# A change to a kernel

A Trainium2 kernel in raw Bass. Each change is traced through the code before it is run; then its result is given, and at the end why.

## The inputs

From the reference program:

~~~python
D_MODEL = 1024
BATCH = 1
SEQ = 256
DEPTH = 2
HEAD_DIM = 64
MLA_HEADS = 8
MLA_Q_RANK = 192
MLA_KV_RANK = 128
MLA_NOPE = 64
MLA_ROPE = 32
MLA_V = 64
ROPE_THETA = 10000.0
FOX_HEADS = 8
DSA_HEADS = 8
IDX_HEADS = 8
IDX_DIM = 32
DSA_MAX_TOPK = 256
N_BRANCH = 3
BRANCH_WIDTH = MLA_HEADS * MLA_V
D_FF = 2816
CONV_WIDTH = 3
Q_BLOCK = 128
LN_EPS = 1e-5
RMS_EPS = 1e-6
DEEPNORM_ALPHA = (2 * DEPTH) ** 0.25
DEEPNORM_BETA = (8 * DEPTH) ** -0.25
SPLIT_SIZES = (
    MLA_Q_RANK, MLA_KV_RANK, MLA_ROPE,
    FOX_HEADS * HEAD_DIM, FOX_HEADS * HEAD_DIM, FOX_HEADS * HEAD_DIM, FOX_HEADS,
    DSA_HEADS * HEAD_DIM, HEAD_DIM, HEAD_DIM,
    IDX_HEADS * IDX_DIM, IDX_DIM, IDX_HEADS,
    N_BRANCH * D_MODEL,
)
D_IN = sum(SPLIT_SIZES)
kernel_name = 'hybrid_mla_fox_dsa_deepnorm'
_drawn_inputs = setup_inputs
def setup_inputs(seed: int = 0) -> dict:
    key = jax.random.key(seed)
    ks = jax.random.split(key, 20)
    f32 = jnp.float32
    nrm = lambda k, shape, scale: jax.random.normal(k, shape, f32) * scale
    x = nrm(ks[0], (BATCH, SEQ, D_MODEL), 1.0)
    start = jax.random.randint(ks[1], (BATCH, 1), 0, 1024, dtype=jnp.int32)
    positions = start + jnp.arange(SEQ, dtype=jnp.int32)[None, :]
    w_in = nrm(ks[2], (DEPTH, D_MODEL, D_IN), D_MODEL ** -0.5)
    b_gate = nrm(ks[3], (DEPTH, N_BRANCH, D_MODEL), 0.02)
    b_forget = 1.0 + 3.0 * jax.random.uniform(ks[4], (DEPTH, FOX_HEADS), f32)
    mla_q_norm = 1.0 + nrm(ks[5], (DEPTH, MLA_Q_RANK), 0.02)
    mla_kv_norm = 1.0 + nrm(ks[6], (DEPTH, MLA_KV_RANK), 0.02)
    mla_w_uq = nrm(ks[7], (DEPTH, MLA_Q_RANK, MLA_HEADS * (MLA_NOPE + MLA_ROPE)), MLA_Q_RANK ** -0.5)
    mla_w_ukv = nrm(ks[8], (DEPTH, MLA_KV_RANK, MLA_HEADS * (MLA_NOPE + MLA_V)), MLA_KV_RANK ** -0.5)
    w_branch = nrm(ks[9], (DEPTH, N_BRANCH, BRANCH_WIDTH, D_MODEL), DEEPNORM_BETA * BRANCH_WIDTH ** -0.5)
    w_out = nrm(ks[10], (DEPTH, D_MODEL, D_MODEL), DEEPNORM_BETA * D_MODEL ** -0.5)
    ln1_g = 1.0 + nrm(ks[11], (DEPTH, D_MODEL), 0.02)
    ln1_b = nrm(ks[12], (DEPTH, D_MODEL), 0.02)
    ffn_w_up = nrm(ks[13], (DEPTH, D_MODEL, 2 * D_FF), D_MODEL ** -0.5)
    ffn_conv_w = nrm(ks[14], (DEPTH, CONV_WIDTH, D_FF), CONV_WIDTH ** -0.5)
    ffn_conv_b = nrm(ks[15], (DEPTH, D_FF), 0.02)
    ffn_w_down = nrm(ks[16], (DEPTH, D_FF, D_MODEL), DEEPNORM_BETA * D_FF ** -0.5)
    ln2_g = 1.0 + nrm(ks[17], (DEPTH, D_MODEL), 0.02)
    ln2_b = nrm(ks[18], (DEPTH, D_MODEL), 0.02)
    return {'x': x, 'positions': positions, 'w_in': w_in, 'b_gate': b_gate, 'b_forget': b_forget,
            'mla_q_norm': mla_q_norm, 'mla_kv_norm': mla_kv_norm, 'mla_w_uq': mla_w_uq, 'mla_w_ukv': mla_w_ukv,
            'w_branch': w_branch, 'w_out': w_out, 'ln1_g': ln1_g, 'ln1_b': ln1_b,
            'ffn_w_up': ffn_w_up, 'ffn_conv_w': ffn_conv_w, 'ffn_conv_b': ffn_conv_b, 'ffn_w_down': ffn_w_down,
            'ln2_g': ln2_g, 'ln2_b': ln2_b}
def setup_inputs(seed=0):
    import zlib
    import numpy as np
    out = dict(_drawn_inputs(seed))
    spreads = {}
    factors = {'b_gate': 8.0, 'mla_q_norm': 8.0, 'mla_kv_norm': 8.0, 'ffn_conv_b': 8.0}
    for name, (base, spread) in spreads.items():
        noise = np.random.default_rng([zlib.crc32(name.encode()), seed]).standard_normal(out[name].shape)
        drawn = base * np.exp(spread * noise) if base else spread * noise
        out[name] = __import__('jax').numpy.asarray(drawn.astype(out[name].dtype))
    for name, factor in factors.items():
        out[name] = (out[name] * factor).astype(out[name].dtype)
    return out
~~~

## The kernel

This version passes the check below. Parts that the changes do not touch are left out, as marked.

~~~python
from contextlib import ExitStack
import numpy as np
import concourse.bass as bass
from concourse import mybir
F32 = mybir.dt.float32
# ... lines 6 to 11 stand in the diff
P = 128
T = 256
NT = T // P
DM = 1024
KD = DM // P
H = 8
NB = 3
HD = 64
ROPE = 32
# ... lines 21 to 38 left out
ZW = Z_IW + IH
PANEL = 2048
A_AT, FV_AT, FQ_AT, UQ_AT, FK_AT, KEYS_AT, IQ_AT, UKV_AT, SQ_AT = 0, 2, 4, 6, 7, 9, 10, 11, 12
GATE_AT = 14
BR_AT = GATE_AT + NB * KD // 2
# ... lines 44 to 50 left out
NHI, NLO = 4, 6
EARLY = (A_AT, A_AT + 1)
FIRST_SHIFT = 32
SKEWED = 4
UP_BY_TOKEN = 3
MASKED = 1e30
LOWEST = -3.0e38
TAKEN = -3.3e38
SLOTS = NB * H
PAIRS = SLOTS // 2
FOX, MLA, DSA = 0, 1, 2
# ... lines 62 to 67 stand in the diff
B_FEAT = (6, 7)
B_NOPE, B_ROPE = (0, 1), 2
B_VALUES = (2, 3)
B_TURNED_Q, B_TURNED_K = 5, 4
B_CUM = 4
B_INDEX = (0, 1, 2, 3)
B_PROJ = (4, 5, 7)
B_R = ((2, 3), (0, 1))
# ... lines 76 to 81 left out
FEATURE_NO = {p: sum(n for q, n in FEATURES if q < p) for p, _ in FEATURES}
FEATURE_TILES = sum(n for _, n in FEATURES)
BY_DVE = {FK_AT, FK_AT + 1, KEYS_AT}
PER = dict(
    weights_hi=NP, weights_lo=NP, panel_used=NP, first_hi=3, first_lo=3, third_hi=1, third_lo=1,
    x_ready_0=4, x_ready_1=4, x_turned=4 * NT, x_hi_ready=4 * NT, x_lo_ready=4 * NT,
    vectors_turned=1, vectors_ready=1, gate_bias_ready=1,
    tokens_product=2, tokens_even_ready=2, tokens_odd_ready=2,
    feature_product=7, features_by_act=10, features_by_dve=5,
    latent_squares=1, latent_rms=1, latents_normed=1, latents_turned=1, latents_scaled=1, latents_hi=1, latents_lo=1,
    mla_q_product=1, mla_q_ready=NT, rotations_ready=1, queries_rotated=1, rotated=1, mla_kv_product=2,
    mla_kv_even_ready=2, mla_kv_odd_ready=2,
    forget_logits_ready=1, forget_logs_ready=1, log_forgets_ready=1, decay_product=1, decay_ready=1,
    decay_masked=1,
# ... lines 96 to 102 stand in the diff
    residual_product=4, variances_ready=2 * NT, deviations_ready=2 * NT, up_tokens_product=UP_BY_TOKEN, up_tokens_ready=NT * UP_BY_TOKEN, up_turned=UP_BY_TOKEN,
    conv_first_tap=FT, conv_ready=FT, gelu_ready=FT, hidden_ready=FT, hidden_hi_ready=FT, hidden_lo_ready=FT,
)
def build_program(nc, x, positions, w_in, b_gate, b_forget, q_norm, kv_norm, w_uq, w_ukv, w_branch, w_out,
                  ln1_g, ln1_b, w_up, conv_w, conv_b, w_down, ln2_g, ln2_b, out):
    ctx = ExitStack()
    with ctx:
        def sb(name, shape, dt=F32):
            return ctx.enter_context(nc.sbuf_tensor(name, shape, dt))
        def sem(name):
            return ctx.enter_context(nc.semaphore(name))
# ... lines 114 to 162 left out
        s_gate_ready = sem("gate_ready")
        s_query_rope_turned = sem("query_rope_turned")
        s_key_rope_turned = sem("key_rope_turned")
        s_query_rope_ready = sem("query_rope_ready")
        s_key_rope_ready = sem("key_rope_ready")
        s_key_ropes_ready = sem("key_ropes_ready")
        s_scores_ready = sem("scores_ready")
        s_maxima_ready = sem("maxima_ready")
# ... lines 171 to 176 stand in the diff
        s_outputs_hi_ready = sem("outputs_hi_ready")
        s_outputs_lo_ready = sem("outputs_lo_ready")
        s_proj_product = sem("proj_product")
        s_proj_gated = sem("proj_gated")
        s_merged_added = sem("merged_added")
        s_merged_hi_ready = sem("merged_hi_ready")
        s_merged_lo_ready = sem("merged_lo_ready")
        s_residual_product = sem("residual_product")
# ... lines 185 to 195 left out
        loaded = [ctx.enter_context(nc.semaphore(f"w_loaded{i}")) for i in range(NLO + len(EARLY))]
        s_in = ctx.enter_context(nc.semaphore("inputs_loaded"))
        s_first_in = ctx.enter_context(nc.semaphore("first_quarter_loaded"))
# ... lines 199 to 208 left out
        def at(name, l, count):
            return l * PER[name] + count
# ... lines 211 to 229 left out
        ps = ctx.enter_context(nc.psum_tensor("ps", [P, 8, 512], F32))
        with ExitStack() as over:
            raw = over.enter_context(nc.sbuf_tensor("raw", [P, NLO, PANEL], F32))
        w_lo = sb("w_lo", [P, NLO, PANEL], F32R)
        w_hi = sb("w_hi", [P, NHI, PANEL], F32R)
        x_tok = sb("x_tok", [P, NT, DM])
        sb("beside_x", [P, PADS[0]])
        xt_hi = sb("xt_hi", [P, KD, T], F32R)
# ... lines 238 to 253 left out
        with ExitStack() as over:
            over.enter_context(nc.sbuf_tensor("beside_early", [P, 48], F32))
            early_hi = over.enter_context(nc.sbuf_tensor("early_hi", [P, 2, 4 * ZW], F32R))
# ... lines 257 to 262 left out
        def sized(stack):
            return lambda name, shape, dt=F32: stack.enter_context(nc.sbuf_tensor(name, shape, dt))
        with ExitStack() as att:
            sa = sized(att)
            z1 = sa("z1", [P, NT, ZW])
            gates_early = sa("gates_early", [P, SLOTS // 2, T])
            with ExitStack() as over:
                so = sized(over)
                rel_first = so("rel_first", [P, 4, T])
                rel_second = so("rel_second", [P, 4, 2 * T])
            gates_late = sa("gates_late", [P, SLOTS // 2, T])
            with ExitStack() as over:
# ... lines 275 to 281 stand in the diff
            with ExitStack() as over:
                so = sized(over)
                mg_hi = so("mg_hi", [P, KD, T], F32R)
                mg_lo = so("mg_lo", [P, KD, T], F32R)
            qm_t = sa("qm_t", [P, H, T])
            km_t = sa("km_t", [P, H, T])
            v_tok = sa("v_tok", [P, NT, H * HD])
            sa("beside_last", [P, PADS[3]])
            with ExitStack() as over:
                so = sized(over)
                ot_hi_last = so("ot_hi_last", [P, 4, T], F32R)
                ot_lo_last = so("ot_lo_last", [P, 4, T], F32R)
# ... lines 294 to 297 left out
            with ExitStack() as over:
                so = sized(over)
                pts_odd = so("pts_odd", [P, 2, 3 * P])
# ... lines 301 to 310 left out
            with ExitStack() as lat:
                sl = sized(lat)
# ... lines 313 to 315 left out
                with ExitStack() as over:
                    so = sized(over)
                    c_f = so("c_f", [P, 3, T])
                    cn = so("cn", [P, NT, QR + KVR])
# ... lines 320 to 323 left out
            with ExitStack() as heads:
                sh = sized(heads)
                prob = sh("prob", [P, 2, 2, 3 * P])
# ... lines 327 to 331 left out
        with ExitStack() as ffn:
            sf = sized(ffn)
# ... lines 334 to 349 left out
            with ExitStack() as over:
                early_raw = over.enter_context(nc.sbuf_tensor("early_raw", [P, 2, 4 * ZW], F32))
            early_lo = sf("early_lo", [P, 2, 4 * ZW], F32R)
        with ExitStack() as start:
            ss = sized(start)
# ... lines 355 to 362 left out
        SPAN = (slice(0, P), slice(P, 3 * P))
# ... lines 364 to 373 left out
        def panel_raw(l, p):
            if is_early(l, p):
                return early_raw[:, p - A_AT, :]
            return raw[:, slot_of(l, p, NLO), FIRST_SHIFT if p in EARLY else 0:]
        def panel_lo(l, p):
            if is_early(l, p):
                return early_lo[:, p - A_AT, :]
            return w_lo[:, slot_of(l, p, NLO), FIRST_SHIFT if p in EARLY else 0:]
        def panel_hi(l, p):
            if is_early(l, p):
                return early_hi[:, p - A_AT, :]
            return w_hi[:, slot_of(l, p, NHI), FIRST_SHIFT if p in EARLY else 0:]
        def turned(i):
            return pts_odd if i % 2 else pts_even
# ... lines 388 to 392 left out
        def column(w, c0, f):
            return w[:, c0 + f:c0 + f + 1] if isinstance(f, int) else w[:, bass.ds(f + c0, 1)]
        def tile_at(w, f):
            return w[:, f, :] if isinstance(f, int) else w[:, bass.ds(f, 1), :].rearrange("p a t -> p (a t)")
        def gate_at(u):
            half = gates_early if u < SLOTS // 2 else gates_late
            return half[:, u % (SLOTS // 2), :]
        def split_behind(l, p):
# ... lines 401 to 411 stand in the diff
            k = KD // 2
            return ((slice(None), slice(k * half, k * half + k), slice(P * t, P * t + P)),
                    ps[:, B_X[t][half], :].rearrange("p (k t) -> p k t", t=P))
        def by_head(w, n):
            return w.rearrange("p (h n) -> p h n", n=n)
        def plain_psum(a):
            return ps[HD * a:HD * a + HD, B_NOPE[0]:B_NOPE[1] + 1, :].rearrange("p b (j t) -> p (b j) t", j=2)
        def plain(w, a):
# ... lines 420 to 431 left out
        def loaded_count(l, p):
            return 16 * sum(loads(*divmod(g, NP)) for g in range(l * NP + p + 1)
                            if slot_of(*divmod(g, NP), NLO) == slot_of(l, p, NLO))
# ... lines 435 to 439 left out
        def halves(l, p):
# ... lines 441 to 474 left out
            if p < BR_AT:
                return cut(w_in, 0, KD, C_GATE + T * (p - GATE_AT), 256)
# ... lines 477 to 489 left out
        def first_panel(half):
            panel, rows, to = view(panel_raw(0, A_AT), 4, ZW), 256 * half, 0
            pieces = []
            for c, n in TOK_COLS:
                pieces.append((panel[:, 2 * half:2 * half + 2, to:to + n], weight_rows(w_in, 0, rows, 256, c, n)))
                to += n
            return pieces
# ... lines 497 to 506 left out
                return [(P, slice(0, H * QK)), (QR - P, slice(H * QK, 2 * H * QK))]
            if p == UKV_AT:
                return [(P, slice(0, 1024))]
            if p >= DOWN_AT:
                return [(P, slice(0, 512 * DOWN_K[(p - DOWN_AT) % len(DOWN_K)]))]
            return [(P, slice(0, PANEL))]
        block = ctx.enter_context(nc.Block())
        @block.sync
        def _(sp):
# ... lines 516 to 525 stand in the diff
            load_x(1, 0)
            load_x(0, 1)
            load_x(1, 1)
            big, more, values_in = halves(0, 1)[:3]
            sp.dma_start(*big).then_inc(s_third_in, 16)
            sp.dma_start(*values_in).then_inc(s_third_in, 16)
            sp.dma_start(*more).then_inc(loaded[slot_of(0, 1, NLO)], 16)
            for l in range(DEPTH):
                for p in range(NP):
                    if used_before(l, p, NLO):
# ... lines 536 to 541 stand in the diff
                    if t == 0:
                        sp.wait_ge(s_x_ready_0, normed(DEPTH, 0, half))
                    else:
                        sp.wait_ge(s_x_ready_1, normed(DEPTH, 0, half))
                    sp.dma_start(out[0, P * t:P * t + P, cols], x_tok[:, t, cols]).then_inc(s_out, 16)
            sp.wait_ge(s_out, 16 * 2 * NT)
        @block.tensor
        def _(pe):
            def product(dst, a_hi, a_lo, b_hi, b_lo, first, last):
                pe.matmul(dst, a_hi, b_hi, start=first, stop=False)
# ... lines 552 to 556 left out
            def token_half(l, p, t, k_of, nk, ncol, lhs, dst, first, last):
                whi, wlo = view(panel_hi(l, p), nk, ncol), view(panel_lo(l, p), nk, ncol)
                tok = slice(P * t, P * t + P)
                for k in range(nk):
                    ins = product(dst, lhs[0][:, k_of + k, tok], lhs[1][:, k_of + k, tok], whi[:, k, :], wlo[:, k, :],
                                  first and k == 0, last and k == nk - 1)
                return ins
            def by_token(l, p, k_of, nk, ncol, lhs, banks, first, last):
                pe.wait_ge(s_weights_lo, at("weights_lo", l, p + 1))
                for t in range(NT):
                    yield t, token_half(l, p, t, k_of, nk, ncol, lhs, ps[:, banks[t], 0:ncol], first, last)
            def one_token_first(l, panels, lhs, turn):
                for t in range(NT):
                    for n, (p, c, k_of, nk, first, last) in enumerate(panels):
# ... lines 571 to 578 left out
                        else:
                            ins = token_half(l, p, t, k_of, nk, 512, lhs, ps[:, B_R[c][t], :], first,
# ... lines 581 to 598 left out
            def keep_clock_up(bank, n):
                for _ in range(n):
# ... lines 601 to 617 left out
            def first_token_panel():
                whi, wlo = view(panel_hi(0, A_AT), 4, ZW), view(panel_lo(0, A_AT), 4, ZW)
                for t in range(NT):
                    pe.wait_ge(s_x_lo_ready, t + 1)
                    for k in range(4):
# ... lines 623 to 633 left out
                        ins = product(ps[:, B_TOK[0][t], 0:ZW], xt_hi[:, k, tok], xt_lo[:, k, tok], whi[:, k, :], wlo[:, k, :],
                                      k == 0, False)
                ins.then_inc(s_panel_used, 1)
            def second_token_panel():
                whi, wlo = view(panel_hi(0, A_AT + 1), 4, ZW), view(panel_lo(0, A_AT + 1), 4, ZW)
                for k in range(4):
# ... lines 640 to 643 left out
                    for t in range(NT):
# ... lines 645 to 647 left out
                        ins = product(ps[:, B_TOK[0][t], 0:ZW], xt_hi[:, 4 + k, tok], xt_lo[:, 4 + k, tok], whi[:, k, :],
# ... lines 649 to 652 left out
            def token_panel(l, chunk, half):
                if chunk == 0:
                    pe.wait_ge(s_x_lo_ready, at("x_lo_ready", l, 4))
                first, ncol = ((A_AT, ZW), (FV_AT, H * HD))[chunk]
                for t, ins in by_token(l, first + half, 4 * half, 4, ncol, (xt_hi, xt_lo), B_TOK[chunk], half == 0, half == 1):
# ... lines 658 to 660 left out
            def token_panel_half(l, t, chunk, half):
                first, ncol = ((A_AT, ZW), (FV_AT, H * HD))[chunk]
                if t == 0:
                    pe.wait_ge(s_weights_lo, at("weights_lo", l, first + half + 1))
                pe.wait_ge(s_x_lo_ready, at("x_lo_ready", l, 2 * t + half + 1))
                ins = token_half(l, first + half, t, 4 * half, 4, ncol, (xt_hi, xt_lo), ps[:, B_TOK[chunk][t], 0:ncol],
# ... lines 667 to 678 left out
            def feature_panel(l, p):
# ... lines 680 to 683 left out
                for i in range(n):
# ... lines 685 to 687 left out
                    for k in range(KD):
                        ins = product(feature_psum(p, i), whi[:, k, cols], wlo[:, k, cols], xt_hi[:, k, :], xt_lo[:, k, :],
# ... lines 690 to 737 left out
            def gate_tile(l, s):
                p = GATE_AT + s // 2
# ... lines 740 to 747 left out
                for k in range(KD):
                    ins = product(ps[:, B_GATE[s % 2], 0:T], whi[:, k, cols], wlo[:, k, cols],
                                  xt_hi[:, k, :], xt_lo[:, k, :], k == 0, k == KD - 1)
# ... lines 751 to 788 left out
            def scores(l, i):
# ... lines 790 to 799 left out
                        if b == MLA:
                            q, k = qm_t[0:QK, 2 * j + a, :], km_t[0:QK, 2 * j + a, :]
                        elif b == FOX:
                            q, k = spread_rows(fq_t, a)[:, j, :], spread_rows(fk_t, a)[:, j, :]
                        else:
                            q, k = spread_rows(sq_t, a)[:, j, :], spread_rows(sk_t, a)
                        ins = pe.matmul(ps[:, B_S[a], SPAN[t]], q[:, P * t:P * t + P], k[:, 0:P * (t + 1)],
                                        start=True, stop=True)
# ... lines 808 to 823 stand in the diff
                    b, j = divmod(i, 4)
                    dst = ps[:, B_O, T * (i % 2):T * (i % 2) + T]
                    for c, cols in ((0, slice(0, T)), (1, slice(T, 3 * P))):
                        for a in range(2):
                            h = 2 * j + a
                            if b == DSA:
                                v = z1[:, c, Z_SV:Z_SV + HD]
                            else:
                                v = (fv, v_tok)[b][:, c, HD * h:HD * h + HD]
                            ins = pe.matmul(dst[HD * a:HD * a + HD, P * c:T], v, turned(i)[:, a, cols], start=c == 0, stop=c == 1)
                ins.then_inc(s_pairs_output, 1)
            def branch_panel(l, q, tiles=range(4)):
# ... lines 836 to 839 left out
                for jj in tiles:
                    u = 8 * n + 4 * c + jj
                    if u < 2:
                        pe.wait_ge(s_gate_ready, at("gate_ready", l, SLOTS - 1 + u))
# ... lines 844 to 853 left out
            def ffn_up(l, f):
# ... lines 855 to 858 left out
                for i in range(2):
                    for k in range(KD):
                        cols = slice(P * i, P * i + P)
                        ins = product(ps[:, B_UP[f % len(B_UP)], T * i:T * i + T], whi[:, k, cols], wlo[:, k, cols],
                                      xt_hi[:, k, :], xt_lo[:, k, :], k == 0, k == KD - 1)
                ins.then_inc(s_panel_used, 1)
            def up_by_token(l, t, f, turn):
# ... lines 866 to 871 left out
                for k in range(KD):
# ... lines 873 to 876 left out
                    ins = product(ps[:, B_UP_TOK[f], 0:2 * P], xt_hi[:, k, tok], xt_lo[:, k, tok], whi[:, k, :], wlo[:, k, :],
# ... lines 878 to 880 left out
                else:
                    ins.then_inc(s_panel_used, 1)
                if turn:
                    turn_x(l, 1, 1, (1,))
            def turn_up(l, f):
                pe.wait_ge(s_up_tokens_ready, at("up_tokens_ready", l, UP_BY_TOKEN + f + 1))
                for i in range(2):
                    for t in range(NT):
# ... lines 889 to 898 stand in the diff
                    keep_clock_up(B_X[1][1], 8)
                    turn_x(l, 0, 0, (0,))
                    keep_clock_up(B_X[1][1], 20)
                    first_token_panel()
                    second_token_panel()
                    token_panel(l, 1, 0)
                    token_panel(l, 1, 1)
                    turn_vectors(l)
# ... lines 907 to 931 left out
                feature_panel(l, SQ_AT)
                index_logits(l, 0)
                feature_panel(l, SQ_AT + 1)
                index_logits(l, 1)
                for s in range(LAST_SLOT + 1):
                    if s < SLOTS:
                        gate_tile(l, s)
                    if SLOTS <= s:
# ... lines 940 to 954 stand in the diff
                    branch_panel(l, q)
                one_token_first(l, [(OUT_AT + i, i % 2, 4 * (i // 2), 4, i < 2, i >= 2) for i in range(4)], (mg_hi, mg_lo), 2)
                for f in range(UP_BY_TOKEN):
                    up_by_token(l, 0, f, f == UP_BY_TOKEN - 1)
                for f in range(UP_BY_TOKEN):
                    up_by_token(l, 1, f, False)
                turn_up(l, 0)
                turn_up(l, 1)
# ... lines 963 to 967 left out
                for c in range(2):
                    for g in range(ng if c == 0 else ng - SKEWED):
                        k0, nk = sum(DOWN_K[:g]), DOWN_K[g]
                        if c == 0:
                            pe.wait_ge(s_hidden_lo_ready, at("hidden_lo_ready", l, k0 + nk))
                        for t, ins in by_token(l, DOWN_AT + ng * c + g, k0, nk, 512, (ht_hi, ht_lo), B_R[c],
                                               g == 0, g == ng - 1):
                            if g == ng - 1 and t == 0:
                                ins.then_inc(s_residual_product, 1)
# ... lines 977 to 983 stand in the diff
                if l == DEPTH:
                    return
                act.wait_ge(loaded[slot_of(l, p, NLO)], loaded_count(l, p))
                if used_before(l, p, NHI):
                    act.wait_ge(s_panel_used, used_before(l, p, NHI))
                for n, cols in panel_extents(p):
                    ins = act.activation(panel_hi(l, p)[0:n, cols], panel_raw(l, p)[0:n, cols], ACT.Copy)
                ins.then_inc(s_weights_hi, 1)
            def x_hi(l, j, t, parts=range(2)):
                for half in parts:
                    act.wait_ge(s_x_turned, at("x_turned", l, x_order(l, j, t, half) + 1))
                    dst, src = x_half(t, half)
                    act.activation(xt_hi[dst], src, ACT.Copy).then_inc(s_x_hi_ready, 1)
# ... lines 997 to 1000 left out
            def features_out(l, p):
                dst, scale, at0 = {FQ_AT: (fq_t, -HD ** -0.5, 0), FQ_AT + 1: (fq_t, -HD ** -0.5, 2), IQ_AT: (iq_t, 1.0, 0),
                                   SQ_AT: (sq_t, -HD ** -0.5, 0), SQ_AT + 1: (sq_t, -HD ** -0.5, 2)}[p]
                first = {FQ_AT: 1, FQ_AT + 1: 2, IQ_AT: 5, SQ_AT: 6, SQ_AT + 1: 7}[p]
                for i in range(2):
                    if i == 0:
                        act.wait_ge(s_feature_product, at("feature_product", l, first))
# ... lines 1008 to 1031 left out
            def gate(l, s):
                if s % 2 == 1:
                    act.wait_ge(s_panel_used, at("panel_used", l, GATE_AT + s // 2 + 1))
# ... lines 1035 to 1038 left out
            def query_rope_out(l):
                act.wait_ge(s_query_rope_turned, at("query_rope_turned", l, 1))
                for r in range(4):
                    src = ps[ROPE * r:ROPE * r + ROPE, B_TURNED_Q, :].rearrange("p (g t) -> p g t", g=2)
                    ins = act.activation(qm_t[HD:QK, r:H:4, :], src, ACT.Copy)
                ins.then_inc(s_query_rope_ready, 1)
            def key_rope_out(l):
                act.wait_ge(s_key_rope_turned, at("key_rope_turned", l, 1))
                act.activation(km_t[HD:QK, 0, :], ps[0:ROPE, B_TURNED_K, 0:T], ACT.Copy).then_inc(s_key_rope_ready, 1)
            def softmax_exp(l, i, a):
                act.wait_ge(s_maxima_ready, at("maxima_ready", l, 2 * i + a + 1))
                for t in range(NT):
                    p = prob[:, i % 2, a, SPAN[t]]
                    ins = act.activation(p, p, ACT.Exp, scale=-1.0, bias=least[:, i % 2, a, t:t + 1],
# ... lines 1053 to 1059 stand in the diff
                act.activation(two_outputs(g)[0], ps[:, B_O, :].rearrange("p (i t) -> p i t", i=2),
                               ACT.Copy).then_inc(s_outputs_hi_ready, 1)
            def merged_hi(l, j):
                act.wait_ge(s_merged_added, at("merged_added", l, (NB - 2) * KD + j + 1))
                act.activation(mg_hi[:, j, :], merged[:, j, :], ACT.Copy, scale=0.5).then_inc(s_merged_hi_ready, 1)
            def deviation(l, j, t):
                act.wait_ge(s_variances_ready, at("variances_ready", l, NT * j + t + 1))
                act.activation(dev[:, t:t + 1], mv[:, t, 1:2], ACT.Sqrt, bias=eps[:, 0:1]).then_inc(s_deviations_ready, 1)
            def up_tokens_out(l, t, f):
# ... lines 1069 to 1080 left out
            def gelu(l, f, buf, first):
                act.wait_ge(s_conv_ready, at("conv_ready", l, f + 1))
                if not first:
# ... lines 1084 to 1088 left out
            def load_vectors(l):
                one = bass.ds(l, 1)
                for dst, src in (
# ... lines 1092 to 1098 left out
                ):
                    act.dma_start(dst, src).then_inc(s_vecs, 16)
# ... lines 1101 to 1104 left out
            for dst, src in first_panel(0)[2:]:
                act.dma_start(dst, src).then_inc(s_first_in, 16)
            act.wait_ge(s_setup, 1)
            act.activation(scratch[:, 0:1], eps[:, 0:1], ACT.Copy)
            for dst, src in first_panel(1)[2:]:
                act.dma_start(dst, src).then_inc(loaded[slot_of(0, 0, NLO)], 16)
            for dst, src in halves(0, 1)[3:]:
                act.dma_start(dst, src).then_inc(s_third_in, 16)
            for l in range(DEPTH):
                if l == 0:
                    for part, cols in enumerate(FIRST_PARTS):
                        if part == 1:
                            x_hi(l, 0, 0, (0,))
                        if part == 0:
                            act.wait_ge(s_first_in, 16 * len(TOK_COLS))
                        elif part == 1:
                            act.wait_ge(s_second_in, 16)
                        else:
                            act.wait_ge(loaded[slot_of(0, 0, NLO)], loaded_count(0, 0))
# ... lines 1124 to 1130 left out
                    for half, cols in enumerate(PANEL_HALVES):
                        if half == 0:
                            act.wait_ge(s_third_in, 16 * len(TOK_COLS))
                        else:
                            act.wait_ge(loaded[slot_of(0, 1, NLO)], loaded_count(0, 1))
# ... lines 1136 to 1146 left out
                for p in range(GATE_AT):
# ... lines 1148 to 1194 left out
                    if p == FV_AT + 1:
                        act.wait_ge(s_forget_logits_ready, at("forget_logits_ready", l, 1))
                        act.activation(fe[:], fe[:], ACT.Exp)
                        act.drain()
                        act.activation(fl[:], fe[:], ACT.Ln, bias=1.0).then_inc(s_forget_logs_ready, 1)
                features_out(l, SQ_AT + 1)
                index_relu(l, 1)
                split_hi(l, GATE_AT + 2)
# ... lines 1203 to 1213 stand in the diff
                    if s % 2 == 1 and s < SLOTS:
                        split_hi(l, GATE_AT + s // 2 + 3)
                    if s < SLOTS - 1:
                        gate(l, s)
                    if SLOTS <= s:
                        split_hi(l, BR_AT + s - SLOTS + 3)
                outputs_hi(l, PAIRS // 2 - 1)
                split_hi(l, OUT_AT)
# ... lines 1222 to 1280 left out
        def _(dve):
# ... lines 1282 to 1290 left out
            def x_lo(l, j, t, half):
                dve.wait_ge(s_x_hi_ready, at("x_hi_ready", l, x_order(l, j, t, half) + 1))
                dst, src = x_half(t, half)
                dve.tensor_tensor(xt_lo[dst], src, xt_hi[dst].bitcast(F32), ALU.subtract).then_inc(s_x_lo_ready, 1)
# ... lines 1295 to 1342 left out
            def rotate(first, second, c, s, tmp, out1, out2):
                for i, (a, b) in enumerate(((first, c), (second, s), (first, s), (second, c))):
# ... lines 1345 to 1373 left out
                dve.drain()
                dve.match_replace(ixw[:, SPAN[t]], top8[:], ixw[:, SPAN[t]], TAKEN)
            def selection(l):
                dve.drain()
                dve.tensor_scalar(selm[:], ixw[:], (LOWEST + TAKEN) / 2, MASKED, ALU.is_gt, ALU.mult)
                dve.drain()
                dve.tensor_tensor(selm[:], selm[:], mask3[:], ALU.add)
            def row_least(l, i):
# ... lines 1382 to 1388 stand in the diff
                    h = 2 * j + a
                    for t in range(NT):
                        src, dst = ps[:, B_S[a], SPAN[t]], prob[:, i % 2, a, SPAN[t]]
                        if b == DSA:
                            dve.scalar_tensor_tensor(dst, dist[:, t, 0:P * (t + 1)], 2.0 ** -(8 * (h + 1) / H), src,
                                                     ALU.mult, ALU.add)
                    if b == DSA:
                        dve.drain()
                    for t in range(NT):
                        src, dst = ps[:, B_S[a], SPAN[t]], prob[:, i % 2, a, SPAN[t]]
                        if b == DSA:
                            src = dst
# ... lines 1401 to 1404 left out
                        ins = dve.tensor_tensor_reduce(dst, src, more, 1.0, 3.0e38, ALU.add, ALU.min,
                                                       accum_out=least[:, i % 2, a, t:t + 1])
                    ins.then_inc(s_maxima_ready, 1)
            def normalise(l, i):
                dve.wait_ge(s_probs_ready, at("probs_ready", l, 2 * i + 2))
                dve.reciprocal(rinv[:, i % 2, :, :], rsum[:, i % 2, :, :])
                dve.drain()
                for a in range(2):
                    for t in range(NT):
                        p = prob[:, i % 2, a, SPAN[t]]
# ... lines 1415 to 1421 stand in the diff
                hi, lo = two_outputs(g)
                dve.tensor_tensor(lo, ps[:, B_O, :].rearrange("p (i t) -> p i t", i=2), hi.bitcast(F32),
                                  ALU.subtract).then_inc(s_outputs_lo_ready, 1)
            def merge(l, q, tiles=range(4)):
                n, c = divmod(q, 2)
                if q == 0 and 0 in tiles:
                    dve.wait_ge(s_gate_ready, at("gate_ready", l, SLOTS))
                for jj in tiles:
# ... lines 1430 to 1508 left out
            def hidden(l, f, buf, first):
                dve.wait_ge(s_gelu_ready, at("gelu_ready", l, f + 1))
                if not first:
# ... lines 1512 to 1525 left out
            for l in range(DEPTH):
# ... lines 1527 to 1555 left out
                for p in range(GATE_AT):
# ... lines 1557 to 1581 left out
                        dve.tensor_copy(plain(km_t, 1), plain_psum(1)).then_inc(s_mla_kv_odd_ready, 1)
                    if p == FV_AT + 1:
                        forget_logits(l)
                    if p == 4:
                        log_forget(l)
                    if p == FK_AT + 1:
                        rotate_keys(l)
                    if l == 0 and p == SQ_AT:
                        dve.wait_ge(s_setup, 2)
# ... lines 1591 to 1597 stand in the diff
                    if s % 2 == 0 and s < SLOTS:
                        split_lo(l, GATE_AT + s // 2 + 2)
# ... lines 1600 to 1606 stand in the diff
                        split_lo(l, BR_AT + 2)
                        merge(l, 0, (2,))
                        normalise(l, PAIRS - 1)
                        merge(l, 0, (3,))
                    if s == SLOTS + 1:
                        merge(l, 1, (0, 1))
                        probs_even_out(l, PAIRS - 1)
                        merge(l, 1, (2, 3))
                    if s == SLOTS + 2:
                        merge(l, 2)
                    if SLOTS <= s:
                        split_lo(l, BR_AT + s - SLOTS + 3)
# ... lines 1619 to 1624 left out
                outputs_lo(l, PAIRS // 2 - 1)
# ... lines 1626 to 1687 left out
        def _(pool):
            def positions_turned():
# ... lines 1690 to 1703 left out
                    pool.drain()
                    pool.tensor_tensor(ang[:], shift[:], ang[:], ALU.add)
                    pool.drain()
                pool.tensor_scalar(angc[:], ang[:], np.pi / 2, 1.0, ALU.add, ALU.mult)
                pool.drain()
                pool.tensor_scalar(turns[:], angc[:], np.pi, -2 * np.pi, ALU.is_gt, ALU.mult)
                pool.drain()
                pool.tensor_tensor(angc[:], angc[:], turns[:], ALU.add)
# ... lines 1712 to 1717 stand in the diff
            pool.wait_ge(s_pool, 1)
            pool.affine_select(out=ident[:], in_=ident[:], compare_op=ALU.not_equal, fill=1.0, base=0,
                               pattern=[[-1, P]], channel_multiplier=1).then_inc(s_pool, 1)
            pool.wait_ge(s_pool, 2)
            pool.tensor_copy(ident_b[:], ident[:]).then_inc(s_const, 1)
            for c in (0, 2):
                block_ = mask3[:, P * c:P * c + P]
                ins = pool.affine_select(out=block_, in_=block_, compare_op=ALU.is_ge, fill=MASKED, base=0,
# ... lines 1726 to 1732 left out
            for l in range(DEPTH):
# ... lines 1734 to 1740 left out
                for t in range(NT):
# ... lines 1742 to 1746 left out
                        if h == 0:
                            pool.tensor_scalar(ix[:, SPAN[t]], r, w, 1.0, ALU.mult, ALU.mult)
                        else:
                            pool.tensor_scalar(r, r, w, 1.0, ALU.mult, ALU.mult)
                    for h in range(1, IH):
                        r = rel[:, h % 4, keys * (h // 4):keys * (h // 4) + keys]
                        pool.drain()
                        pool.tensor_tensor(ix[:, SPAN[t]], ix[:, SPAN[t]], r, ALU.add)
# ... lines 1755 to 1760 stand in the diff
                        pool.wait_ge(s_merged_added, at("merged_added", l, u - 2 * KD + 1))
                    pool.tensor_tensor(merged[:, u % KD, :], merged[:, u % KD, :], gated[:, u % NGATED, :],
                                       ALU.add).then_inc(s_merged_added, 1)
    return nc
_ARGS = ["x", "positions", "w_in", "b_gate", "b_forget", "mla_q_norm", "mla_kv_norm", "mla_w_uq", "mla_w_ukv",
         "w_branch", "w_out", "ln1_g", "ln1_b", "ffn_w_up", "ffn_conv_w", "ffn_conv_b", "ffn_w_down", "ln2_g", "ln2_b"]
def kernel(**inputs):
    import concourse.bacc as bacc
# ... lines 1769 to 1775 left out
~~~

## The check

Each version is built for the chip and then run in the instruction-level simulator with its race detector on. The run must end, and the outputs must be finite and agree with the reference within bounds. A version can fail by a data race, a semaphore race, a deadlock, NaN or inf, wrong values, a read of memory that it has not written, or a refusal by the build. The simulator fills memory that was never written with NaN and refuses most reads of bytes that still belong to an earlier tile.

## Change 1, to the kernel above

~~~diff
--- before.py
+++ after.py
@@ -6,6 +6,7 @@
 F32R = mybir.dt.float32r
 BF16 = mybir.dt.bfloat16
 I32 = mybir.dt.int32
+U16 = mybir.dt.uint16
 ACT = mybir.ActivationFunctionType
 ALU = mybir.AluOpType
 AX = mybir.AxisListType
@@ -62,6 +63,8 @@
 W_BRANCH = (1, 0, 2)
 LAG_S, LAG_E, LAG_T, LAG_V = 1, 2, 3, 4
 LAST_SLOT = 2 * (PAIRS - 1) + LAG_V
+CROSSED = range(2, PAIRS - 2)
+LAG_X = 5
 B_S, B_PT, B_GATE, B_O, B_QK = (0, 1), (2, 3), (4, 5), 6, 7
 B_TOK = ((0, 1), (2, 3))
 B_LAT = (4, 5)
@@ -96,7 +99,8 @@
     index_product=NT, index_relu_ready=NT, index_masked=NT, selection_ready=1,
     gate_product=SLOTS // 2, gate_ready=SLOTS, query_rope_turned=1, key_rope_turned=1, query_rope_ready=1, key_rope_ready=1, key_ropes_ready=1,
     scores_ready=PAIRS, maxima_ready=SLOTS, probs_ready=SLOTS, probs_normed=SLOTS,
-    probs_turned=SLOTS, turned_even_ready=PAIRS, turned_odd_ready=PAIRS,
+    probs_turned=2 * (PAIRS - len(CROSSED)), turned_even_ready=PAIRS - len(CROSSED), turned_odd_ready=PAIRS - len(CROSSED),
+    probs_split=2 * len(CROSSED), probs_crossed=2 * len(CROSSED), probs_joined=2 * len(CROSSED),
     pairs_output=PAIRS // 2, outputs_hi_ready=PAIRS // 2, outputs_lo_ready=PAIRS // 2,
     proj_product=NB * KD * 3 // 4, proj_gated=NB * KD, merged_added=(NB - 1) * KD, merged_hi_ready=KD,
     merged_lo_ready=KD,
@@ -171,6 +175,9 @@
         s_probs_ready = sem("probs_ready")
         s_probs_normed = sem("probs_normed")
         s_probs_turned = sem("probs_turned")
+        s_probs_split = sem("probs_split")
+        s_probs_crossed = sem("probs_crossed")
+        s_probs_joined = sem("probs_joined")
         s_turned_even_ready = sem("turned_even_ready")
         s_turned_odd_ready = sem("turned_odd_ready")
         s_pairs_output = sem("pairs_output")
@@ -275,7 +282,13 @@
                 so = sized(over)
                 merged = so("merged", [P, KD, T])
                 gated = so("gated", [P, NGATED, T])
+            with ExitStack() as over:
+                so = sized(over)
+                prob_halves = so("prob_halves", [P, 2, 2, 3 * P], U16)
             fq_t = sa("fq_t", [P, 4, T])
+            with ExitStack() as over:
+                so = sized(over)
+                halves_crossed = so("halves_crossed", [P, 2, 6, P], U16)
             fk_t = sa("fk_t", [P, 4, T])
             fv = sa("fv", [P, NT, H * HD])
             sa("beside_merged", [P, PADS[2]])
@@ -401,11 +414,17 @@
             if l == 0:
                 return [p + 2] if p >= 1 else []
             return {0: [], 1: [4], 2: [5], 3: []}.get(p, [p + 2])
+        def crossed_before(i, a):
+            return 2 * (i - CROSSED.start) + a
+        def turned_no(i):
+            return i if i < CROSSED.start else i - len(CROSSED)
+        def values_slot(g):
+            return 4 * g + LAG_V + (3 if 2 * g in CROSSED else 2)
         def even_slot_pair(s, lag):
             i, odd = divmod(s - lag, 2)
             return [i] if not odd and 0 <= i < PAIRS else []
-        def fourth_slot_pairs(s, lag):
-            return [i // 2 for i in even_slot_pair(s, lag) if i % 2]
+        def values_in(s):
+            return [g for g in range(PAIRS // 2) if values_slot(g) == s]
         def spread_rows(w, a):
             return w[HD * a:HD * a + HD]
         def x_half(t, half):
@@ -516,10 +535,17 @@
             def load_x(t, half):
                 cols = slice(512 * half, 512 * half + 512)
                 sp.dma_start(x_tok[:, t, cols], x[0, P * t:P * t + P, cols]).then_inc(s_x_in[2 * half + t], 16)
+            def cross_probs(l, i):
+                for a in range(2):
+                    n = crossed_before(i, a)
+                    sp.wait_ge(s_probs_split, at("probs_split", l, n + 1))
+                    if l > 0 or n >= 2:
+                        sp.wait_ge(s_probs_joined, at("probs_joined", l, n - 1))
+                    sp.dma_start_transpose(halves_crossed[:, a], prob_halves[:, a].rearrange("p u k -> p (u k)")).then_inc(s_probs_crossed, 16)
             load_x(0, 0)
-            (dst, src), values_in = first_panel(0)[:2]
+            (dst, src), first_values_in = first_panel(0)[:2]
             sp.dma_start(dst[:, 0:1, :], src[:, 0:1, :]).then_inc(s_first_in, 16)
-            sp.dma_start(*values_in).then_inc(s_first_in, 16)
+            sp.dma_start(*first_values_in).then_inc(s_first_in, 16)
             sp.dma_start(dst[:, 1:2, :], src[:, 1:2, :]).then_inc(s_second_in, 16)
             for dst, src in first_panel(1)[:2]:
                 sp.dma_start(dst, src).then_inc(loaded[slot_of(0, 0, NLO)], 16)
@@ -536,6 +562,8 @@
                         sp.wait_ge(s_panel_used, used_before(l, p, NLO))
                     for dst, src in halves(l, p) if (l, p) not in ((0, 0), (0, 1)) else []:
                         sp.dma_start(dst, src).then_inc(loaded[slot_of(l, p, NLO)], 16)
+                    if p - GATE_AT - NLO in CROSSED:
+                        cross_probs(l, p - GATE_AT - NLO)
             for t in range(NT):
                 for half in range(2):
                     cols = slice(512 * half, 512 * half + 512)
@@ -808,16 +836,19 @@
                 ins.then_inc(s_scores_ready, 1)
             def turn_probs(l, i):
                 if i > 0:
-                    pe.wait_ge(s_turned_even_ready, at("turned_even_ready", l, i))
-                    pe.wait_ge(s_turned_odd_ready, at("turned_odd_ready", l, i))
+                    pe.wait_ge(s_turned_even_ready, at("turned_even_ready", l, turned_no(i)))
+                    pe.wait_ge(s_turned_odd_ready, at("turned_odd_ready", l, turned_no(i)))
                 for a in range(2):
                     pe.wait_ge(s_probs_normed, at("probs_normed", l, 2 * i + a + 1))
                     for c in range(3):
                         ins = pe.transpose(ps[:, B_PT[a], P * c:P * c + P], prob[:, i % 2, a, P * c:P * c + P], ident[:])
                     ins.then_inc(s_probs_turned, 1)
             def values(l, g):
-                pe.wait_ge(s_turned_even_ready, at("turned_even_ready", l, 2 * g + 2))
-                pe.wait_ge(s_turned_odd_ready, at("turned_odd_ready", l, 2 * g + 2))
+                if 2 * g in CROSSED:
+                    pe.wait_ge(s_probs_joined, at("probs_joined", l, crossed_before(2 * g + 2, 0)))
+                else:
+                    pe.wait_ge(s_turned_even_ready, at("turned_even_ready", l, turned_no(2 * g + 1) + 1))
+                    pe.wait_ge(s_turned_odd_ready, at("turned_odd_ready", l, turned_no(2 * g + 1) + 1))
                 if g > 0:
                     pe.wait_ge(s_outputs_lo_ready, at("outputs_lo_ready", l, g))
                 for i in (2 * g, 2 * g + 1):
@@ -889,10 +920,6 @@
                         ins = pe.transpose(ps[:, B_UP[f % len(B_UP)], T * i + P * t:T * i + P * t + P],
                                            u_tok[:, t, f, P * i:P * i + P], ident[:])
                 ins.then_inc(s_up_turned, 1)
-            def products_behind_last():
-                for first in range(0, 64, 8):
-                    for _ in range(6):
-                        pe.matmul(ps[:, 4, 0:T], xt_hi[:, 0, first:first + P], w_hi[:, 0, 0:T], start=True, stop=True)
             pe.wait_ge(s_const, N_CONST)
             for l in range(DEPTH):
                 if l == 0:
@@ -940,15 +967,16 @@
                         branch_panel(l, s - SLOTS, (0, 1))
                     for i in even_slot_pair(s, LAG_S):
                         scores(l, i)
-                    for i in even_slot_pair(s, LAG_T):
-                        turn_probs(l, i)
-                    for g in fourth_slot_pairs(s, LAG_V):
+                    for g in values_in(s):
                         if s < SLOTS:
                             pe.transpose(ps[:, B_QK, 0:P], ident[:], ident[:])
                         else:
                             pe.wait_ge(s_maxima_ready, at("maxima_ready", l, SLOTS))
                             pe.transpose(ps[:, B_S[0], 0:P], ident[:], ident[:])
                         values(l, g)
+                    for i in even_slot_pair(s, LAG_T):
+                        if i not in CROSSED:
+                            turn_probs(l, i)
                     if SLOTS <= s:
                         branch_panel(l, s - SLOTS, (2, 3))
                 for q in range(LAST_SLOT - SLOTS + 1, 2 * NB):
@@ -977,7 +1005,6 @@
                         ins.then_inc(s_panel_used, 1)
                 one_token_first(l, [(NP - ng + g, 1, sum(DOWN_K[:g]), DOWN_K[g], False, g == ng - 1)
                                     for g in range(ng - SKEWED, ng)], (ht_hi, ht_lo), SKEWED - 1 if l < DEPTH - 1 else None)
-            products_behind_last()
         @block.scalar
         def _(act):
             def split_hi(l, p):
@@ -1053,7 +1080,7 @@
                                          accum_out=rsum[:, i % 2, a, t:t + 1])
                 ins.then_inc(s_probs_ready, 1)
             def probs_odd_out(l, i):
-                act.wait_ge(s_probs_turned, at("probs_turned", l, 2 * i + 2))
+                act.wait_ge(s_probs_turned, at("probs_turned", l, 2 * turned_no(i) + 2))
                 act.activation(turned(i)[:, 1, :], ps[:, B_PT[1], 0:3 * P], ACT.Copy).then_inc(s_turned_odd_ready, 1)
             def outputs_hi(l, g):
                 act.wait_ge(s_pairs_output, at("pairs_output", l, g + 1))
@@ -1203,11 +1230,12 @@
                 act.wait_ge(s_gate_bias_ready, at("gate_bias_ready", l, 1))
                 for s in range(LAST_SLOT + 1):
                     for i in even_slot_pair(s, LAG_T + 1):
-                        probs_odd_out(l, i)
+                        if i not in CROSSED:
+                            probs_odd_out(l, i)
                     for i in even_slot_pair(s, LAG_E):
                         softmax_exp(l, i, 0)
                         softmax_exp(l, i, 1)
-                    for g in fourth_slot_pairs(s, LAG_V + 1):
+                    for g in values_in(s - 1):
                         outputs_hi(l, g)
                     if s == SLOTS - 1:
                         gate(l, s)
@@ -1382,7 +1410,10 @@
                 b, j = divmod(i, 4)
                 dve.wait_ge(s_scores_ready, at("scores_ready", l, i + 1))
                 if i >= 2:
-                    dve.wait_ge(s_probs_turned, at("probs_turned", l, 2 * i - 2))
+                    if i - 2 in CROSSED:
+                        dve.wait_ge(s_probs_split, at("probs_split", l, crossed_before(i - 2, 2)))
+                    else:
+                        dve.wait_ge(s_probs_turned, at("probs_turned", l, 2 * turned_no(i - 2) + 2))
                 if i == 0:
                     dve.wait_ge(s_decay_masked, at("decay_masked", l, 1))
                 for a in range(2):
@@ -1415,7 +1446,7 @@
                         ins = dve.tensor_scalar(p, p, rinv[:, i % 2, a, t:t + 1], None, ALU.mult)
                     ins.then_inc(s_probs_normed, 1)
             def probs_even_out(l, i):
-                dve.wait_ge(s_probs_turned, at("probs_turned", l, 2 * i + 1))
+                dve.wait_ge(s_probs_turned, at("probs_turned", l, 2 * turned_no(i) + 1))
                 dve.tensor_copy(turned(i)[:, 0, :], ps[:, B_PT[0], 0:3 * P]).then_inc(s_turned_even_ready, 1)
             def outputs_lo(l, g):
                 dve.wait_ge(s_outputs_hi_ready, at("outputs_hi_ready", l, g + 1))
@@ -1591,7 +1622,7 @@
                         dve.scalar_tensor_tensor(dist[:], dist[:], -1.0, dist[:], ALU.mult, ALU.max)
                 for s in range(LAST_SLOT + 1):
                     for i in even_slot_pair(s, LAG_T + 1):
-                        if i < PAIRS - 1:
+                        if i < PAIRS - 1 and i not in CROSSED:
                             probs_even_out(l, i)
                     for i in even_slot_pair(s, LAG_E):
                         row_least(l, i)
@@ -1600,7 +1631,7 @@
                     for i in even_slot_pair(s, LAG_E + 1):
                         if i < PAIRS - 1:
                             normalise(l, i)
-                    for g in fourth_slot_pairs(s, LAG_V + 1):
+                    for g in values_in(s - 1):
                         outputs_lo(l, g)
                     if s == SLOTS:
                         merge(l, 0, (0, 1))
@@ -1712,6 +1743,18 @@
                 pool.drain()
                 pool.tensor_scalar(ang[:], ang[:], PI_BELOW, -PI_BELOW, ALU.min, ALU.max)
                 pool.tensor_scalar(angc[:], angc[:], PI_BELOW, -PI_BELOW, ALU.min, ALU.max).then_inc(s_setup, 1)
+            def split_probs(l, i):
+                if i == CROSSED.start:
+                    pool.wait_ge(s_scores_ready, at("scores_ready", l, 4))
+                for a in range(2):
+                    pool.wait_ge(s_probs_normed, at("probs_normed", l, 2 * i + a + 1))
+                    pool.tensor_copy(prob_halves[:, a], prob[:, i % 2, a, :].bitcast(U16).rearrange("p (k u) -> p u k", u=2)).then_inc(s_probs_split, 1)
+            def join_probs(l, i):
+                pool.wait_ge(s_pairs_output, at("pairs_output", l, i // 2))
+                for a in range(2):
+                    pool.wait_ge(s_probs_crossed, 16 * at("probs_crossed", l, crossed_before(i, a) + 1))
+                    pool.tensor_copy(turned(i)[:, a, :].bitcast(U16).rearrange("p (k u) -> p u k", u=2),
+                                     halves_crossed[:, a].rearrange("p (u c) t -> p u (c t)", u=2)).then_inc(s_probs_joined, 1)
             pool.memset(ident[:], 0.0)
             pool.memset(mask3[:], 0.0)
             pool.memset(tri[:], 1.0).then_inc(s_pool, 1)
@@ -1755,6 +1798,9 @@
                     pool.drain()
                     pool.affine_select(out=ixw[:, SPAN[t]], in_=ix[:, SPAN[t]], compare_op=ALU.is_ge, fill=LOWEST,
                                        base=P * t, pattern=[[-1, P * (t + 1)]], channel_multiplier=1).then_inc(s_index_masked, 1)
+                for i in CROSSED:
+                    split_probs(l, i)
+                    join_probs(l, i)
                 for u in range(KD, NB * KD):
                     pool.wait_ge(s_proj_gated, at("proj_gated", l, u + 1))
                     if u >= 2 * KD:
~~~

### Trace

1. The diff in order.
 - `U16` is added.
 - `CROSSED = range(2, PAIRS - 2)` and `LAG_X` are added; `LAG_X` has no use in the printed lines.
 - `PER`: probs_turned and turned_* shrink to the uncrossed pairs; probs_split, probs_crossed and probs_joined are added, with three semaphores.
 - `prob_halves` and `halves_crossed` are laid over the places of `fq_t` and `fk_t`.
 - New helpers: `crossed_before`, `turned_no`, `values_slot`, `values_in`.
 - SP gets `cross_probs`, called in the panel loop; a local is renamed `first_values_in`.
 - PE: `turn_probs` and `values` get new counts, `values` moves ahead of `turn_probs` in a slot, and `products_behind_last` is removed.
 - ACT and DVE: crossed pairs are skipped, and output slots are renumbered.
 - Pool gets `split_probs` and `join_probs`.

2. Numbers. SLOTS = 24, PAIRS = 12, CROSSED = 2..9 (8 pairs), LAST_SLOT = 26. probs_turned is 8 per layer and turned_even 4. The three new counts are 16 per layer. `crossed_before(2,0)` = 0 and `crossed_before(9,1)` = 15. `turned_no` maps 0, 1, 10, 11 to 0, 1, 2, 3. `turn_probs(10)` waits turned_even for 2 (pairs 0 and 1) and raises probs_turned to 5 and 6; `probs_even_out(10)` waits 2*2+1 = 5. These agree.

3. Space and aliasing. `prob_halves` takes 2*2*384*2 = 3072 bytes, under `fq_t`'s 4096. `halves_crossed` takes 2*6*128*2 = 3072, under `fk_t`'s 4096. Both also lie inside `merged` (8192 bytes), which starts at the same place. Can the Pool copy overwrite `fq_t` before the FOX scores read it? `split_probs(2)` waits scores_ready for 4, and pairs 0..3 are the FOX pairs. The DMA into `halves_crossed` follows that split. Both overlays are safe at the front.

4. The back of the overlay: `merged` is written from `merge(l, 0, (0, 1))` in DVE slot 24. `values_slot(4)` = 16+4+3 = 23, so `outputs_lo(4)` runs in DVE slot 24, on the lines above the merge. It waits outputs_hi_ready, which follows pairs_output 5, which follows PE's wait for probs_joined 16. The joins have then read all of `halves_crossed`, and the transposes all of `prob_halves`. Layer 1's writes to `fq_t` and `fk_t` come behind the same chain.

5. The transposed operands. `prob_halves[:, a]` is [128, 768] uint16 after the rearrange and `halves_crossed[:, a]` is [128, 6, 128]. The Trainium skill's page "DMA: Bandwidth & Descriptors" allows the transpose from SP, with a 2-byte dtype, an SBUF destination and partitions in multiples of 16; all hold. Pool touches only SBUF, and uint16 values are exact in fp32. The (k u) to (u k) split makes six 128-wide blocks ordered u-major, and the join reads "(u c) t", putting halves back together. Only one stream transposes, SP's. The 32-byte alignment of the bases cannot be totalled from the printed lines.

6. `prob` reuse. `row_least(4)` overwrites the buffer of pair 2 and waits probs_split for `crossed_before(2, 2)` = 2, both halves copied. `row_least(11)` waits `crossed_before(9,2)` = 16. `row_least(2)` waits probs_turned 2*0+2 = 2. Every reader is waited for.

7. `pts` reuse. `join_probs(2)` and `(3)` wait pairs_output 1, so `values(0)` has read both buffers; `join_probs(8)` waits 4, meaning `values(3)`. For pair 10, `probs_even_out` follows `turn_probs(10)`, which PE issues in slot 23 behind `values(4)` thanks to the moved loop. Matmuls complete in program order, so this holds too.

8. Is there a cycle? SP holds `cross_probs(2)` behind the load of panel 22, waiting for normalise(2) in DVE slot 7. Those slots need gate panels 14 to 19, already loaded. `cross_probs(9)` stands after panel 29, which is the last that ACT slot 24 splits. Pool's `join_probs(4)` needs pairs_output 2 from `values(1)` in slot 11, which needs joins 2 and 3 only; `split_probs(5)` comes after, and `row_least(7)`, in slot 16, needs it. `values(4)` in slot 23 needs join 9, which needs pairs_output 4 from slot 19. No wait points forward.

9. Buffers of the DMA. Pool rewrites `prob_halves[:, a]` for pair i+1 only after `join_probs(i)`, which waited on the crossing. `cross_probs` rewrites `halves_crossed[:, a]` after joined n-1, meaning index n-2, the same half of the last pair. For layer 1, n = 0 waits 16-1 = 15, again index 14. The intended counts are right, provided each count on probs_crossed means what it says.

10. Does it? For each a, SP issues `dma_start_transpose(...).then_inc(s_probs_crossed, 16)`. Pair 2, layer 0: n = 0 waits split 1 and issues; n = 1 waits split 2 and issues. The guard `n >= 2` skips the joined wait. Nothing on SP waits for the first DMA to finish, and split 2 is raised by Pool straight after split 1, independently of the DMA. Two DMAs on one semaphore are then in flight.

11. Pool's wait in `join_probs(2)` for a = 0 is `16 * (0 + 1)` = 16. The same DMA page says that a DMA's increment is made of separate engine completions, that completion is not FIFO per issuing engine, and that a wait for 16·(k+1) can be filled by early completions of the next DMA in flight on that semaphore. So 16 can consist of, say, 12 from a = 0 and 4 from a = 1. The join would then read `halves_crossed[:, 0]` before it has landed.

12. Does a later wait close it? For pair 5, n = 6 waits joined 5 (indices 0..4) and n = 7 waits joined 6 (0..5). Neither contains index 6, so n = 7 is issued while n = 6 may be in flight. Pool then waits 16*7 = 112. At the last pair, n = 14 and 15 repeat it with 16*15 = 240. Between pairs it closes, since `split_probs(i+1)` comes after both joins of pair i. Only the pair of halves is exposed, but in every crossed pair and both layers.

13. Among the other multi-DMA semaphores in the printed code, `s_first_in` and `s_third_in` are waited at `16 * len(TOK_COLS)`, `loaded` at its full `loaded_count`, `s_out` at its total, and `s_x_in` is one semaphore per quarter. Those printed waits take the total or use separate semaphores; probs_crossed is waited in the middle of two.

14. The removed `products_behind_last` carries no wait or increment in its printed body. `first_values_in` keeps the old use and avoids shadowing the new helper only inside SP. Neither matters.

15. Weighing. Layout, counts, overlays and progress close. The fault left is the intermediate wait on probs_crossed with two increments outstanding, present from the first crossed pair on every schedule. It shows as a wait that different DMAs' increments can meet; the stale read of `halves_crossed` follows from it. The forecast is a semaphore race, with some room for a simulator that treats one queue's transposes as ordered.

Verdict before the run: it fails with a semaphore race (chance of passing: 22 in 100).

### Result

The version failed with a semaphore race.

~~~text
SemaphoreRace: Pool (I-10290) waits for semaphore $161 probs_crossed >= 16, which can be met by SP (I-127) (incremented it to 16) and also by SP (I-129) (incremented it to 32): on hardware the wait may pass after either.
~~~

## Trying a fix

Steps 10 to 12 found it: Pool's `probs_crossed >= 16` is the a = 0 wait of `join_probs(2)`, and I-127 and I-129 are SP's two transposes, to 16 and 32. One wait for the pair's full total before either join suffices, without another semaphore or an SP stall.

~~~diff
--- before.py
+++ after.py
@@ -1752,6 +1752,6 @@
             def join_probs(l, i):
                 pool.wait_ge(s_pairs_output, at("pairs_output", l, i // 2))
+                pool.wait_ge(s_probs_crossed, 16 * at("probs_crossed", l, crossed_before(i, 2)))
                 for a in range(2):
-                    pool.wait_ge(s_probs_crossed, 16 * at("probs_crossed", l, crossed_before(i, a) + 1))
                     pool.tensor_copy(turned(i)[:, a, :].bitcast(U16).rearrange("p (k u) -> p u k", u=2),
                                      halves_crossed[:, a].rearrange("p (u c) t -> p u (c t)", u=2)).then_inc(s_probs_joined, 1)
~~~

Pair 2 now waits for 32 and pair 9 for 256, and 512 in layer 1. The next pair's transposes need its splits, which Pool issues after this wait, so no later increment can help meet it. SP issues a = 1 on joins of earlier pairs only, so no cycle arises. The remaining risk is a layout or aliasing fault in the overlays or the transpose that the first race hid; the printed counts show none. Chance of passing: 82 in 100.

The patched version passed the check.

The pass confirms that waiting for both transposes' increments together cures the fault; it was not run on a chip. Pool gives up overlapping the a = 0 join with the a = 1 crossing. The forecast's counts 32, 256 and 512 recompute. Its "on joins of earlier pairs only" is incomplete: SP also waits for `probs_split` of the current pair, but Pool raises that before the new wait, so no cycle follows. No printed place repeats the slip.

## Why change 1 failed

The deciding rule is in the message and in the Trainium skill's page "DMA: Bandwidth & Descriptors": a DMA's 16 is made of separate engine completions, so two DMAs in flight on one semaphore can fill an intermediate count together. Before the change PE turned these pairs and raised `s_probs_turned` by one per half, in program order, so a middle count was exact.

A chip could be harmed too: Pool may copy `halves_crossed[:, 0]` before it has landed (not run).

The trace in hindsight. The trace's forecast was right. Steps 10 and 11 decided it. Step 12's counts recompute: n = 6 waits joined 5, n = 7 waits joined 6, and the waits of 112 and 240 are right.

Step 3's "`merged` (8192 bytes), which starts at the same place" holds: the diff prints `merged` first in its block, and that block closes before `prob_halves` and `fq_t` are allocated. Step 14 is false about the rename: SP still binds the name in `big, more, values_in = halves(0, 1)[:3]`, so the helper stays shadowed there, harmlessly, since no printed SP line calls it. Step 5 left the 32-byte base alignment open; the patched version keeps the same buffers, so the check accepts them, while a chip is not settled by that. Step 8's panel 29 and slot numbers recompute from printed lines, but that the panel loads keep ahead rests partly on left-out ones, `used_before` among them; the patched version's pass, with the other waits kept, shows no deadlock in the simulator.

To carry over. When a change issues two DMAs on one semaphore and waits for each count in turn, check that something orders the second issue after the wait for the first count or after the first DMA's completion; otherwise wait for the total of both before using either buffer, or give each buffer in flight its own semaphore.
